# A change to a kernel

A Trainium2 kernel in raw Bass. Each change is traced through the code before it is run; then its result is given, and at the end why.

## The inputs

From the reference program:

~~~python
D_MODEL = 1024
BATCH = 1
SEQ = 512
DEPTH = 2
LRU_WIDTH = D_MODEL
LRU_BLOCKS = 8
LRU_BLOCK = LRU_WIDTH // LRU_BLOCKS
CONV_WIDTH = 4
LRU_C = 8.0
FOX_HEADS = 16
FOX_HEAD_DIM = D_MODEL // FOX_HEADS
FOX_WIDTH = FOX_HEADS * FOX_HEAD_DIM
FOX_BLOCK = 128
MLSTM_HEADS = 8
MLSTM_HEAD_DIM = D_MODEL // MLSTM_HEADS
MLSTM_WIDTH = MLSTM_HEADS * MLSTM_HEAD_DIM
MLSTM_CHUNK = 64
N_BRANCHES = 3
PEER_HEADS = 8
PEER_TOPK = 16
N_KEYS = 128
N_EXPERTS = N_KEYS * N_KEYS
PEER_QDIM = 256
PEER_HALF = PEER_QDIM // 2
PEER_BLOCK = 64
NORM_EPS = 1e-6
IN_SIZES = (LRU_WIDTH, 3 * FOX_WIDTH, FOX_HEADS, 3 * MLSTM_WIDTH, 2 * MLSTM_HEADS, MLSTM_WIDTH, N_BRANCHES * D_MODEL)
IN_COLS = LRU_WIDTH + 3 * FOX_WIDTH + FOX_HEADS + 3 * MLSTM_WIDTH + 2 * MLSTM_HEADS + MLSTM_WIDTH + N_BRANCHES * D_MODEL
kernel_name = 'hybrid_rglru_fox_mlstm_peer'
~~~

The reference program's inputs, by name, type and shape:

~~~text
x: float32 [1, 512, 1024]
norm1_w: float32 [2, 1024]
w_in: float32 [2, 1024, 11296]
lru_conv_w: float32 [2, 4, 1024]
lru_conv_b: float32 [2, 1024]
lru_wa: float32 [2, 8, 128, 128]
lru_ba: float32 [2, 1024]
lru_wx: float32 [2, 8, 128, 128]
lru_bx: float32 [2, 1024]
lru_lambda: float32 [2, 1024]
fox_fgate_b: float32 [2, 16]
mlstm_igate_b: float32 [2, 8]
mlstm_fgate_b: float32 [2, 8]
mlstm_norm_w: float32 [2, 1024]
merge_gate_b: float32 [2, 3072]
w_br_lru: float32 [2, 1024, 1024]
w_br_fox: float32 [2, 1024, 1024]
w_br_mlstm: float32 [2, 1024, 1024]
w_out: float32 [2, 1024, 1024]
norm2_w: float32 [2, 1024]
peer_wq: float32 [2, 1024, 2048]
peer_subkeys1: float32 [2, 128, 128]
peer_subkeys2: float32 [2, 128, 128]
peer_u: float32 [2, 16384, 1024]
peer_v: float32 [2, 16384, 1024]
final_norm_w: float32 [1024]
~~~

## The kernel

This version passes the check below. Parts that the changes do not touch are left out, as marked.

~~~python
from contextlib import ExitStack
from itertools import chain
import concourse.bass as bass
from concourse import mybir
import numpy as np
F32 = mybir.dt.float32
F32R = mybir.dt.float32r
I32 = mybir.dt.int32
U32 = mybir.dt.uint32
ALU = mybir.AluOpType
ACT = mybir.ActivationFunctionType
AX = mybir.AxisListType
ds = bass.ds
P = 128
SEQ = 512
D = 1024
DEPTH = 2
TT = SEQ // P
KC = D // P
EPS = 1e-6
FOX_H, FOX_D = 16, 64
ML_H, ML_D = 8, 128
CONV = 4
TOPK = 16
N_KEYS = 128
# ... lines 26 to 53 left out
SPILLED = NCHUNK // 4 - KEPT
# ... lines 55 to 57 left out
AHEAD_IN = dict(FQ=12, MB=24, MQ=12, MC=16)
AHEAD_AT = {p: sum(list(AHEAD_IN.values())[:n]) for n, p in enumerate(AHEAD_IN)}
# ... lines 60 to 64 left out
ROUNDS = dict(LRU=2, FZ=1, FV=2, MA=4, FQ=3, MV=2, MB=4, MO=2, MQ=4, MC=4, OUT=2, WQ=4, UE=NCHUNK // 4, VE=NCHUNK // 4)
NROUND = sum(ROUNDS.values())
ROUND0 = {p: sum(list(ROUNDS.values())[:n]) for n, p in enumerate(ROUNDS)}
NSTREAM = 4 * ROUND0["UE"]
# ... lines 69 to 90 left out
def fox_round(i):
    return ("FQ", i - 1) if i else ("FZ", 0)
class Count:
    def __init__(self, sem, plan, credit=0):
        self.sem, self.plan, self.credit, self.start = sem, plan, credit, {}
        n = 0
        for phase, (iters, per) in plan.items():
            self.start[phase] = n
            n += iters * per
        self.total = n
    def at(self, L, phase, i, n):
        return L * self.total + i * self.plan[phase][1] + (self.start[phase] + n + self.credit)
class Chain:
    def __init__(self, eng, count, L, phase, i):
        self.eng, self.count, self.where, self.n = eng, count, (L, phase, i), 0
    def step(self, ins):
        ins.then_inc(self.count.sem, 1)
        self.n += 1
    def wait(self):
        self.eng.wait_ge(self.count.sem, self.count.at(*self.where, self.n))
    def close(self):
# ... lines 112 to 131 stand in the diff
for _i in range(4):
    _next = _i < 3
    FILLS[6] += [f"num{_i}0", f"num{_i}1"] + [f"G{_i + 1}0", f"G{_i + 1}1"] * _next
# ... lines 135 to 137 left out
def build(nc, x_in, w_stream, w_lru, pvec, nrows, fnorm, u_tab, v_tab, out):
# ... lines 139 to 141 left out
    with ExitStack() as ctx:
        def sb(name, shape, dt=F32):
            return ctx.enter_context(nc.sbuf_tensor(name, shape, dt))
        def sem(name):
            return ctx.enter_context(nc.semaphore(name))
        bank = [ctx.enter_context(nc.psum_tensor(f"bank{b}", [P, SEQ], F32)) for b in range(2)]
# ... lines 148 to 156 left out
        att_at = nc.sbuf_base
        att = sb("att", [P, 8192])
# ... lines 159 to 173 left out
        pv = sb("pv", [P, PV_KEPT])
        nwb = sb("nwb", [P, D])
        yT = big[:, 0:KC, :]
        merged = big[:, KC:2 * KC, :]
# ... lines 178 to 189 stand in the diff
        q_scale = sb("q_scale", [P, 2])
        inv = sb("inv", [P, P])
        mask_q = sb("mask_q", [P, P])
        mask_k = sb("mask_k", [P, P])
# ... lines 194 to 199 stand in the diff
        nsp = sb("nsp", [P, KC])
        hnw = sb("hnw", [P, KC])
        lp = sb("lp", [P, 3, KC])
        first_expert = sb("first_expert", [P, 1])
# ... lines 204 to 212 left out
        row_parts = sb("row_parts", [P, 2, SEQ], F32R)
        sel = sb("sel", [P, 4, P], F32R)
        gst_all = nc.alloc_sbuf_tensor_at("gst", [P, 4 * ND], F32, offset=row_parts_at)
        gcol = sb("gcol", [P, TT, ML_H])
# ... lines 217 to 222 left out
        gt = [att[:, 6656 + j * SEQ:6656 + (j + 1) * SEQ] for j in range(2)]
        mtmp = att[:, 7680:7680 + SEQ]
        xc = [merged[:, 0:4, :], yT[:, 4:8, :]]
        R = merged[:, 4:8, :]
# ... lines 227 to 236 stand in the diff
        gb = att[:, 4096:4608]
        gdm = att[:, 4608:5120].rearrange("p (s n) -> p s n", s=4)
        em = att[:, 5120:6144].rearrange("p (a n) -> p a n", a=2)
        hh = att[:, 6144:7168].rearrange("p (a n) -> p a n", a=2)
# ... lines 241 to 298 left out
        pool_step = sem("pool_step")
# ... lines 300 to 305 left out
        proj_done = sem("proj_done")
# ... lines 307 to 318 left out
        out_ready = sem("out_ready")
        waits_taken = sem("waits_taken")
# ... lines 321 to 328 stand in the diff
        filled = {4 + b: Count(sem(f"filled{4 + b}"), {p: n for p, n in work[b].items() if p not in ("ACC", "N1", "N2")}) for b in range(4)}
        one = lambda *names: {n: (1, 1) for n in names}
        layer_done = Count(sem("layer_done"), one("L"), 1)
        each_tile = dict(N1=(1, TT), N2=(1, TT))
        square_done = Count(sem("square_done"), dict(N1=(1, 2 * TT), N2=(1, 2 * TT)))
# ... lines 334 to 337 left out
        xt_filled = Count(sem("xt_filled"), dict(N1=(1, KC), N2=(1, KC)))
# ... lines 339 to 351 left out
        hn_ready = Count(sem("hn_ready"), one("N2"))
        zexp_in = Count(sem("zexp_in"), one("P", "G"))
        zexp_out = Count(sem("zexp_out"), one("P", "G"))
        rows_ready = Count(sem("rows_ready"), dict(G=(1, 3)))
# ... lines 356 to 359 left out
        ea_ready = Count(sem("ea_ready"), dict(LRU=(2, 2)))
        q_ready = Count(sem("q_ready"), dict(LRU=(2, 1)))
# ... lines 362 to 370 stand in the diff
        wts_ready = Count(sem("wts_ready"), dict(MQ=(4, 8)))
        values_centred = Count(sem("values_centred"), dict(MB=(4, 1)), 1)
# ... lines 373 to 379 left out
        best_done = Count(sem("best_done"), dict(WQ=(4, 1)), 1)
        wsm_in = Count(sem("wsm_in"), dict(T=(TT, 1)))
        wsm_out = Count(sem("wsm_out"), dict(T=(TT, 1)))
# ... lines 383 to 391 left out
        dve_step = Count(sem("dve_step"), dict(
            P=(1, 17), GE=(1, 1), LRU=(1, 32), G=(1, 22), FQ=(4, 16), MB=(4, 1), MQ=(4, 6),
            WQ=(3, 82)))
# ... lines 395 to 398 left out
        def stand(eng):
            eng.sem_inc(waits_taken, 1)
# ... lines 401 to 406 left out
        def sums_of(count, L, what, p, i):
            first = int(what in "GM")
# ... lines 409 to 414 left out
        def drnd(L, phase, i):
            return L * NDRAIN + i + DRAIN0[phase]
        def slots_done(L, phase, i, n):
            return 4 * rnd(L, phase, i) + (n + 4)
# ... lines 419 to 424 left out
        def _(sp):
# ... lines 426 to 453 left out
            def ahead_load(L, n, b, to=None):
                src = u_tab[ds(L * N_KEYS * N_KEYS + P * n + 4 * TURN0 * P, P), :].rearrange("(e a) d -> a e d", a=32)
                to = ahead_raw[b] if to is None else to
# ... lines 457 to 464 left out
            def single_rounds(L, ph, r0):
                first, count = AHEAD_AT[ph], AHEAD_IN[ph]
# ... lines 467 to 506 left out
            def query_round(L, i):
                for s in range(4):
                    sp.wait_ge(proj_done, slots_done(L, "WQ", i, s - 3))
                    src = w_stream[L * NSTREAM + (4 * i + (4 * ROUND0["WQ"] + s))].rearrange("(k b) n -> b k n", b=32)
# ... lines 511 to 513 left out
            def load_expert(L, i, s):
                src = u_tab[ds(L * N_KEYS * N_KEYS + 4 * P * i + s * P, P), :].rearrange("(e a) d -> a e d", a=32)
# ... lines 516 to 543 left out
            def load_weights(i, q):
                sp.dma_start(win[q].rearrange("p b i t -> p b (i t)"),
                             w_spill[0:NB - 1, :, ds(4 * WB * i, 4 * WB)].rearrange("b p n -> p b n")).then_inc(w_loaded[q], 16)
            load_params(0)
            with sp.Fori(0, DEPTH) as L:
                sp.wait_ge(layer_done.sem, layer_done.at(L, "L", 0, 0))
                sp.dma_start(wgate, pvec[L][:, PV_KEPT:PV]).then_inc(wgate_ready, 16)
                load_round(L, 0, lambda s: w_stream[L * NSTREAM + s], 2, params_of_half(L))
                with sp.Fori(1, ROUND0["FZ"]) as r:
                    load_round(L, r, lambda s: w_stream[L * NSTREAM + (4 * r + s)])
                load_round(L, ROUND0["FZ"], lambda s: w_stream[L * NSTREAM + (4 * (ROUND0["FQ"] - 1) + s)])
# ... lines 555 to 561 stand in the diff
                with sp.Fori(ROUND0["MQ"], ROUND0["MQ"] + 2) as r:
                    stream_round(L, r)
                single_rounds(L, "MQ", ROUND0["MQ"] + 2)
# ... lines 565 to 603 left out
                sp.wait_ge(chosen.sem, chosen.at(L, "T", DENSE - 1, 1))
# ... lines 605 to 650 left out
        def _(pool):
# ... lines 652 to 669 left out
                nc.gpsimd.memset(starts[:, n:n + 1], float(STARTS[n])).then_inc(starts_ready, 1)
            pool.wait_ge(consts_ready, 5)
            nc.gpsimd.affine_select(out=q_scale[:, 0:1], in_=q_scale[:, 0:1], compare_op=ALU.is_ge, fill=0.0,
# ... lines 673 to 679 stand in the diff
                stand(pool)
                nc.gpsimd.indirect_dma_start(
# ... lines 682 to 684 left out
            def expert_low(L, r, s):
                pool.wait_ge(hi_done.sem, hi_done.at(L, "UE", r, s + 1))
                src = raw[s] if isinstance(r, int) and turned_ahead(r) else ring[2 + s % 2]
# ... lines 688 to 701 left out
            def split_round(L, ph, i, slots=range(4)):
                for s in slots:
                    if ph == "WQ":
                        pool.wait_ge(wq_ready[s], 64 * (ROUNDS["WQ"] * L + i) + 64)
                    else:
                        pool.wait_ge(w_ready[s], loaded(L, ph, i))
                    pool.wait_ge(proj_done, slots_done(L, ph, i, s - 1))
                    split_parts(s % 2, ring[s][:, :], D, L, ph, i, s)
            def split_rounds(L, ph):
                with pool.Fori(0, ROUNDS[ph]) as i:
                    split_round(L, ph, i)
            with pool.Fori(0, DEPTH) as L:
# ... lines 714 to 716 left out
                nc.gpsimd.memset(row_parts[:, :, :].bitcast(F32), 0.0).then_inc(rows_clear, 1)
                pool.wait_ge(wgate_ready, 16 * L + 16)
                pool.wait_ge(proj_done, slots_done(L, "LRU", 0, 0))
                split_parts(1, wgate, KC * GATES, L, "G", 0, 0)
                split_round(L, "LRU", 0, (0,))
                pool.wait_ge(filled[4].sem, filled[4].at(L, "G", 0, 1))
# ... lines 723 to 742 stand in the diff
                def gate_rows(i):
                    for n, at in enumerate((G_AT, M_AT)):
                        nc.gpsimd.tensor_copy(sel[:, 2 * n:2 * n + 2, :], ident[:, at + 2 * i:at + 2 * i + 2]
                                              .unsqueeze(2).to_broadcast([P, 2, P])).then_inc(sel_ready.sem, 1)
                split_round(L, "MQ", 0, (0, 1))
                pool.wait_ge(filled[7].sem, filled[7].at(L, "MQ", 0, 0))
                pool.wait_ge(filled[6].sem, filled[6].at(L, "MQ", 0, 0))
# ... lines 750 to 752 left out
                for i in range(1, 4):
                    pool.wait_ge(filled[6].sem, sums(filled, L, f"G{i - 1}1"))
# ... lines 755 to 771 left out
                        pool.wait_ge(eidx_ready.sem, eidx_ready.at(L, "T", 0, 2))
# ... lines 773 to 782 left out
        def _(pe):
# ... lines 784 to 786 left out
            def fill_wait(b, L, ph, i, n):
                pe.wait_ge(drained[b].sem, drained[b].at(L, ph, i, n))
# ... lines 789 to 899 left out
            with pe.Fori(0, DEPTH) as L:
                turn_tokens(L, "N1")
                pe.wait_ge(split_ready.sem, split_ready.at(L, "G", 0, 1))
# ... lines 903 to 908 left out
                        pe.wait_ge(drained_sem[s], drnd(L, "LRU", i) + 2)
# ... lines 910 to 927 left out
                merge(L, "MA", y_hi_lru, ("LRU", 0, 2))
                pe.wait_ge(rows_ready.sem, rows_ready.at(L, "G", 0, 3))
                fill_wait(7, L, "COLS", 0, 0)
                stand(pe)
# ... lines 932 to 966 stand in the diff
                                                         pr[:, u % 2, kb * P:(kb + 1) * P], ident[:, :])
                            mm.then_inc(filled[6].sem, 1)
                            n6 += 1
                        elif kind == "V":
                            pe.wait_ge(drained_sem[6], drained[6].at(L, "FQ", i, u + 1))
                            fill_wait(7, L, "FQ", i, n7)
# ... lines 973 to 1005 left out
                        pe.wait_ge(drained_sem[s], drnd(L, "MQ", i) + 2)
# ... lines 1007 to 1019 left out
                                pe.wait_ge(wts_ready.sem, wts_ready.at(L, "MQ", i, 4 * p + s + 1))
# ... lines 1021 to 1026 left out
                    pe.wait_ge(ready.sem, ready.at(L, "MQ", i, p + 1))
# ... lines 1028 to 1033 left out
                        pe.wait_ge(sel_ready.sem, sel_ready.at(L, "MQ", 0, 2))
# ... lines 1035 to 1037 left out
                for i in range(4):
                    if i < 3:
                        beside = project_beside(L, "MQ", i + 1, x_parts(xl_mix), 6)
                        share = [4, 2, 2, 2, 2, 2, 2]
                    else:
                        beside = project_beside(L, "MC", 0, x_parts(xl_mix), 6, range(2))
                        share = [4, 1, 1, 1, 1, 0, 0]
                    def dense():
# ... lines 1046 to 1057 left out
                        pe.wait_ge(sel_ready.sem, sel_ready.at(L, "MQ", i + 1, 2))
# ... lines 1059 to 1082 left out
                    pe.wait_ge(y_lo_ready.sem, y_lo_ready.at(L, "MQ", 2, 1))
# ... lines 1084 to 1087 left out
                    pe.wait_ge(y_lo_ready.sem, y_lo_ready.at(L, "MQ", 3, 1))
                    for s in range(2):
                        terms(s, (KC - 2,))
                    pe.wait_ge(y7_lo_ready.sem, y7_lo_ready.at(L, "MQ", 0, 1))
# ... lines 1092 to 1111 left out
                        pe.wait_ge(drained_sem[s], drnd(L, "WQ", i) + 2)
# ... lines 1113 to 1139 left out
                    pe.wait_ge(chosen.sem, chosen.at(L, "T", d, 1))
                    if d == 0:
                        pe.wait_ge(drained_sem[6], drained[6].at(L, "WQ", ROUNDS["WQ"] - 1, 1))
# ... lines 1143 to 1187 left out
                def last_values(i, s):
# ... lines 1189 to 1200 left out
                    mm.then_inc(proj_done, 1)
                last = ROUNDS["VE"] - 1
# ... lines 1203 to 1208 left out
                for s in range(3):
                    expert_values(last, s, False, False)
# ... lines 1211 to 1218 stand in the diff
                nc.scalar.activation(junk[:, 2 * t + h, :], x[:, t, h * SEQ:(h + 1) * SEQ], ACT.Square, scale=D ** -0.5,
                                     accum_out=stat[:, 4 + h, t:t + 1]).then_inc(square_done.sem, 1)
# ... lines 1221 to 1245 left out
                        act.wait_ge(drained_sem[b], drained[b].at(L, "N1", 0, 0))
# ... lines 1247 to 1254 left out
            def proj_wait(L, ph, i, s):
                act.wait_ge(proj_done, slots_done(L, ph, i, s + 1))
# ... lines 1257 to 1261 left out
                act.wait_ge(lru_done.sem, lru_done.at(L, "LRU", i, 1))
# ... lines 1263 to 1269 left out
            def merged_high(L, i):
                act.wait_ge(merged_ready.sem, merged_ready.at(L, "MC", i, 2))
                nc.scalar.copy(m_hi[:, ds(2 * i, 2), :], merged[:, ds(2 * i, 2), :]).then_inc(y_hi_ready.sem, 1)
# ... lines 1273 to 1278 left out
            with act.Fori(0, DEPTH) as L:
                act.wait_ge(layer_done.sem, layer_done.at(L, "L", 0, 0))
                token_factors(L, "N1", values_there(L))
                evac_norm(L, "N1")
                def exponential(ph, tile):
# ... lines 1284 to 1299 stand in the diff
                    nc.scalar.activation(xc[i][:, s, :], bank[s][:, :], ACT.Identity, scale=pcol("conv_w", (CONV - 1) * KC + k),
                                         bias=pcol("conv_b", k)).then_inc(tap_ready.sem, 1)
# ... lines 1302 to 1305 left out
                            act.wait_ge(filled[b].sem, filled[b].at(L, "LRU", i, s // 2 + 1))
# ... lines 1307 to 1310 left out
                    act.wait_ge(la_ready.sem, la_ready.at(L, "LRU", i, 1))
                    if i == 1:
                        act.wait_ge(th_free.sem, th_free.at(L, "LRU", 0, 1))
                    nc.scalar.activation(TH[:, :, :], R, ACT.Tanh).then_inc(ea_ready.sem, 1)
                def decay_exp(i):
                    act.wait_ge(lru_done.sem, lru_done.at(L, "LRU", i, 0))
                    nc.scalar.activation(A, R, ACT.Exp).then_inc(ea_ready.sem, 1)
                def decay_root(i):
                    act.wait_ge(q_ready.sem, q_ready.at(L, "LRU", i, 1))
                    nc.scalar.activation(TH[:, :, :], TH[:, :, :], ACT.Sqrt, scale=-0.25).then_inc(sq_ready.sem, 1)
# ... lines 1321 to 1329 left out
                decay_exp(0)
                last_tap(1, 2)
# ... lines 1332 to 1343 stand in the diff
                values(L, "FV", 0)
                lru_high(L, 1)
                values(L, "FV", 1)
                for j in range(2):
# ... lines 1348 to 1368 stand in the diff
                        if kind == "V":
                            act.wait_ge(filled[7].sem, filled[7].at(L, "FQ", i, n7 + 1))
                            act.wait_ge(rinv_ready.sem, rinv_ready.at(L, "FQ", i, u + 1))
# ... lines 1372 to 1375 left out
                        if kind == "Y":
                            act.wait_ge(filled[7].sem, filled[7].at(L, "FQ", i, n7 + 1))
                            nc.scalar.copy(yT[:, 2 * i + u, :], bank[7][:, :]).then_inc(drained_sem[7], 1)
                            n7 += 1
                            act.wait_ge(drained_sem[7], drained[7].at(L, "FQ", i, n7))
                            if i == 3 and u == 0:
# ... lines 1382 to 1400 stand in the diff
                with act.Fori(0, 2) as i:
                    for s in range(4):
                        proj_wait(L, "MO", i, s)
                        nc.scalar.activation(og[:, 4 * i + s, :], bank[s][:, :], ACT.Tanh, scale=0.5)\
                            .then_inc(drained_sem[s], 1)
                def query_key(i, s):
                    proj_wait(L, "MQ", i, s)
                    nc.scalar.activation(qk[:, s, :], bank[s][:, :], ACT.Copy, scale=ML_D ** -0.5 if s % 2 == 1 else 1.0)\
                        .then_inc(drained_sem[s], 1)
                def decay_row(i, p):
                    act.wait_ge(filled[6].sem, sums(filled, L, f"G{i}{p}"))
                    if p:
                        act.wait_ge(dec_ready.sem, dec_ready.at(L, "MQ", i, TT))
                    nc.scalar.copy(gb, bank[6][:, :]).then_inc(drained_sem[6], 1)
                def decays(i, p):
                    act.wait_ge(drained_sem[6], sums(drained, L, f"G{i}{p}"))
                    act.wait_ge(gdm_ready.sem, gdm_ready.at(L, "MQ", i, p + 1))
                    for k in range(TT):
                        gs = gcol[:, k, 2 * i + p:2 * i + p + 1]
                        if k < TT - 1:
                            nc.scalar.activation(E[:, p, k, P:SEQ - k * P], gb[:, (k + 1) * P:], ACT.Exp,
                                                 scale=-1.0, bias=gs)
# ... lines 1423 to 1431 left out
                    act.wait_ge(ml_y.sem, ml_y.at(L, "MQ", i, p) - 1)
# ... lines 1433 to 1444 left out
                    act.wait_ge(ml_y.sem, ml_y.at(L, "MQ", i, 2))
# ... lines 1446 to 1486 left out
                act.wait_ge(ml_y.sem, ml_y.at(L, "MQ", 3, 1))
                nc.scalar.copy(y_hi[:, 6, :], yT[:, 6, :]).then_inc(y_hi_ready.sem, 1)
                act.wait_ge(ml_y.sem, ml_y.at(L, "MQ", 3, 2))
# ... lines 1490 to 1511 left out
                        act.wait_ge(filled[4 + s].sem, filled[4 + s].at(L, "WQ", i, 1))
                        if s == 0:
                            act.wait_ge(best_done.sem, best_done.at(L, "WQ", i, 0))
# ... lines 1515 to 1517 left out
                    act.wait_ge(wsm_in.sem, wsm_in.at(L, "T", t, 1))
# ... lines 1519 to 1597 left out
                act.wait_ge(g_used.sem, g_used.at(L, "V", 0, 0))
# ... lines 1599 to 1603 left out
        def _(dve):
# ... lines 1605 to 1615 left out
                dve.wait_ge(square_done.sem, square_done.at(L, ph, 0, 2 * k + 2 if ph == "N1" else TT + k + 1))
# ... lines 1617 to 1708 left out
            with dve.Fori(0, DEPTH) as L:
# ... lines 1710 to 1718 left out
                dve.wait_ge(zexp_out.sem, zexp_out.at(L, "P", 0, 1))
# ... lines 1720 to 1727 left out
                dve.wait_ge(filled[4].sem, filled[4].at(L, "G", 0, 1))
# ... lines 1729 to 1734 left out
                def conv(i, s):
                    k = 4 * i + s
                    dve.wait_ge(tap_ready.sem, tap_ready.at(L, "LRU", i, s + 1))
                    for back in range(1, CONV):
                        ins = V.scalar_tensor_tensor(out=xc[i][:, s, back:], in0=bank[s][:, 0:SEQ - back],
# ... lines 1740 to 1746 left out
                def decay(i):
                    for s in range(4):
                        b = 4 + 2 * (s % 2)
                        dve.wait_ge(drained_sem[b], drained[b].at(L, "LRU", i, s // 2 + 1))
                        ins = V.tensor_scalar(R[:, s, :], R[:, s, :], 1.0, nsp[:, 4 * i + s:4 * i + s + 1], ALU.add, ALU.mult)
# ... lines 1752 to 1755 left out
                    dve.wait_ge(drained_sem[5], drained[5].at(L, "LRU", i, 2))
                    dve.wait_ge(drained_sem[7], drained[7].at(L, "LRU", i, 2))
                    for s in range(4):
                        dve.wait_ge(drained_sem[s], drnd(L, "LRU", i) + 2)
                    ins = V.scalar_tensor_tensor(out=TI[i], in0=TI[i], scalar=1.0, in1=xc[i], op0=ALU.add, op1=ALU.mult)
# ... lines 1761 to 1765 left out
                    dve.wait_ge(ea_ready.sem, ea_ready.at(L, "LRU", i, 2))
# ... lines 1767 to 1770 left out
                def recur(i):
                    dve.wait_ge(sq_ready.sem, sq_ready.at(L, "LRU", i, 1))
                    if i == 0:
                        dve.wait_ge(xc_free.sem, xc_free.at(L, "LRU", 0, 1))
                        V.tensor_tensor(TI[i], TI[i], TH[:, :, :], ALU.mult).then_inc(th_free.sem, 1)
                        dve.wait_ge(th_free.sem, th_free.at(L, "LRU", 0, 1))
# ... lines 1777 to 1779 left out
                    for s in range(4):
                        ins = V.tensor_tensor_scan(yT[:, 4 * i + s, :], A[:, s, :], TI[i][:, s, :], 0.0, ALU.mult, ALU.add)
# ... lines 1782 to 1786 left out
                    dve.wait_ge(y_hi_ready.sem, y_hi_ready.at(L, "LRU", i, 1))
# ... lines 1788 to 1806 left out
                def gate_sums():
# ... lines 1808 to 1812 left out
                    dve.wait_ge(zexp_out.sem, zexp_out.at(L, "G", 0, 1))
# ... lines 1814 to 1823 left out
                    dve.wait_ge(drained_sem[4], drained[4].at(L, "G", 0, 1))
# ... lines 1825 to 1839 left out
                    for at, n, row in split_rows:
                        V.tensor_tensor(row_parts[at:at + n, 1, :], row, row_parts[at:at + n, 0, :].bitcast(F32), ALU.subtract)\
                            .then_inc(rows_ready.sem, 1)
# ... lines 1843 to 1846 left out
                for i, pieces in enumerate((10, 10, 5)):
                    if i == 0:
                        next(row_work)
                    merge_round(L, "MA", i)
                    for _ in range(pieces):
# ... lines 1852 to 1886 stand in the diff
                    c.close()
                scores_and_roots(0, first=True)
                with dve.Fori(1, 3) as i:
# ... lines 1890 to 1921 left out
                    dve.wait_ge(drained_sem[6], summed(drained, "G", p, i))
# ... lines 1923 to 1929 left out
                        dve.wait_ge(filled[b].sem, filled[b].at(L, "MQ", i, 2 * p + s // 2 + 1))
                        dve.wait_ge(dec_ready.sem, dec_ready.at(L, "MQ", i, 4 * p + s + 1))
                        V.tensor_tensor(E[:, p, s, 0:n], bank[b][:, 0:n], E[:, p, s, 0:n], ALU.mult)\
                            .then_inc(drained_sem[b], 1)
                        dve.wait_ge(drained_sem[b], drained[b].at(L, "MQ", i, 2 * p + s // 2 + 1))
# ... lines 1935 to 1944 left out
                    dve.wait_ge(dsq_ready.sem, dsq_ready.at(L, "MQ", i, p + 1))
# ... lines 1946 to 1949 left out
                    dve.wait_ge(dev_ready.sem, dev_ready.at(L, "MQ", i, p + 1))
# ... lines 1951 to 1956 left out
                def heads(c, i):
# ... lines 1958 to 1985 left out
                    dve.wait_ge(y_hi_ready.sem, y_hi_ready.at(L, "MQ", 3, 1))
                    V.tensor_tensor(y_lo[:, 6, :], yT[:, 6, :], y_hi[:, 6, :].bitcast(F32), ALU.subtract)\
                        .then_inc(y_lo_ready.sem, 1)
                    dve.wait_ge(y7_hi_ready.sem, y7_hi_ready.at(L, "MQ", 0, 1))
# ... lines 1990 to 2066 left out
                LAST = ROUNDS["WQ"] - 1
# ... lines 2068 to 2080 left out
                        dve.wait_ge(drained_sem[4 + s], drained[4 + s].at(L, "WQ", i, 1))
# ... lines 2082 to 2173 left out
                    dve.wait_ge(wsm_out.sem, wsm_out.at(L, "T", (0, 2, 3, 1)[t], 1))
# ... lines 2175 to 2182 left out
                        dve.wait_ge(gact_ready.sem, gact_ready.at(L, "V", 0, 1))
# ... lines 2184 to 2396 left out
~~~

## The check

Each version is built for the chip and then run in the instruction-level simulator with its race detector on. The run must end, and the outputs must be finite and agree with the reference within bounds. A version can fail by a data race, a semaphore race, a deadlock, NaN or inf, wrong values, a read of memory that it has not written, or a refusal by the build. The simulator fills memory that was never written with NaN and refuses most reads of bytes that still belong to an earlier tile.

## Change 1, to the kernel above

~~~diff
--- before.py
+++ after.py
@@ -112,20 +112,17 @@
         want = self.count.plan[self.where[1]][1]
         assert self.n == want, f"{self.where[1]}: {self.n} steps, {want} planned"
 def fox_steps():
-    seq = [("C", 0)]
+    seq = []
     for k in range(16 + 3):
+        if 2 <= k < 18:
+            seq.append(("T", k - 2))
         if k < 16:
             seq.append(("S", k))
-        if k % 4 == 2 and k < 13:
-            seq.append(("C", k // 4 + 1))
-        if 2 <= k < 18:
-            seq.append(("T", k - 2))
         if k >= 3:
             seq.append(("V", k - 3))
             if (k - 3) % 8 == 7:
                 seq.append(("Y", (k - 3) // 8))
     return seq
-LAST_C = [n for n, (kind, _) in enumerate(e for e in fox_steps() if e[0] in "CVY") if kind == "C"][-1]
 def fox_beside():
     return [kind in "STV" for kind, _ in fox_steps()]
 FILLS = {6: ["G00", "G01"], 7: ["M00", "M01"]}
@@ -178,12 +175,17 @@
         bflat = big[:, :, :].rearrange("p a n -> p (a n)")
         v_sb = vg[:, 0:KC, :].rearrange("p (t a) c -> p t (a c)", t=TT)
         og = vg[:, KC:2 * KC, :]
+        qk_at = nc.sbuf_base
         qk = sb("qk", [P, 4, SEQ])
+        fox_more_at = nc.sbuf_base
         fox_more = sb("fox_more", [P, 2, SEQ])
-        fox_proj = [att[:, 4608:4608 + 4 * SEQ].rearrange("p (a n) -> p a n", a=4), qk]
-        fox_second = [fox_more, att[:, 6656:6656 + 2 * SEQ].rearrange("p (a n) -> p a n", a=2)]
-        fox_q = [[[fox_proj[z][:, 2 * pp, :], fox_second[z][:, pp, :]] for pp in range(2)] for z in range(2)]
-        fox_k = [[fox_proj[z][:, 2 * pp + 1, :] for pp in range(2)] for z in range(2)]
+        fox_raw = [att[:, 4608 + s * SEQ:4608 + s * SEQ + SEQ] for s in range(4)]
+        def fox_tiles(name, at):
+            return nc.alloc_sbuf_tensor_at(name, [P, 2, SEQ], F32R, offset=at)
+        fox_q = [[fox_tiles("fox_q00", qk_at), fox_tiles("fox_q01", qk_at + 8 * SEQ)],
+                 [fox_tiles("fox_q10", att_at + 4 * 3072), fox_tiles("fox_q11", att_at + 4 * 4608)]]
+        fox_k = [[fox_tiles("fox_k00", fox_more_at), fox_tiles("fox_k01", att_at)],
+                 [fox_tiles("fox_k10", att_at + 4 * 6656), fox_tiles("fox_k11", att_at + 4 * 5632)]]
         ident = sb("ident", [P, P])
         scaled_id = dict(N1=[hn[:, t, D - P:D] for t in range(TT)], N2=[att[:, 6656 + t * P:6656 + t * P + P] for t in range(TT)])
         ones = sb("ones", [P, P])
@@ -194,6 +196,7 @@
         iota_i = sb("iota_i", [P, TOPK], I32)
         iota_f = sb("iota_f", [P, TOPK])
         starts = sb("starts", [P, TOPK])
+        of_head = sb("of_head", [P, FOX_H])
         stat = sb("stat", [P, 6, TT])
         nwc = sb("nwc", [P, 2, KC])
         hb = sb("hb", [P, 5 * KC])
@@ -227,10 +230,8 @@
         TI = [og[:, 0:4, :], merged[:, 0:4, :]]
         A = og[:, 4:8, :]
         TH = qk
-        sc = att[:, 0:1024].rearrange("p (a n) -> p a n", a=2)
         pr = att[:, 1024:2048].rearrange("p (a n) -> p a n", a=2)
         pT = att[:, 2048:3072].rearrange("p (a n) -> p a n", a=2)
-        cb = att[:, 3072:4096].rearrange("p (a n) -> p a n", a=2)
         ytok = att[:, 4096:4608].rearrange("p (t n) -> p t n", t=TT)
         nmax, rsum, rinv = (floor[:, 0, 16 * n:16 * n + 16] for n in range(3))
         E = att[:, 0:4096].rearrange("p (a s n) -> p a s n", a=2, s=4)
@@ -321,8 +322,8 @@
         final_step = sem("final_step")
         drained_sem = [sem(f"drained{b}") for b in range(8)]
         drained = [Count(drained_sem[s], {p: (n, 1) for p, n in DRAINS.items()}, 1) for s in range(4)]
-        work = [dict(N1=(1, 1), G=(1, int(b == 0)), LRU=(2, 2), COLS=(1, int(b == 3)),
-                     FQ=(4, (8, 8, 16, 22)[b]), MQ=(4, (4, 4, 4, 6)[b]), N2=(1, 1), WQ=(4, 1),
+        work = [dict(N1=(1, 1), G=(1, int(b == 0)), LRU=(2, 2), COLS=(1, 2 * int(b == 3)),
+                     FQ=(4, (8, 8, 16, 18)[b]), MQ=(4, (4, 4, 4, 6)[b]), N2=(1, 1), WQ=(4, 1),
                      UT=(DENSE, int(b == 2)), UW=(WROUNDS, 2 * int(b < 2)), ACC=(1, 1))
                 for b in range(4)]
         drained += [Count(drained_sem[4 + b], {p: n for p, n in work[b].items() if p != "UT"}, 1) for b in range(4)]
@@ -362,9 +363,12 @@
         sq_ready = Count(sem("sq_ready"), dict(LRU=(2, 1)))
         lru_done = Count(sem("lru_done"), dict(LRU=(2, 1)), 1)
         merged_ready = Count(sem("merged_ready"), dict(MB=(4, 2), MC=(4, 2)), 1)
-        sel_ready = Count(sem("sel_ready"), dict(FQ=(4, 1), MQ=(4, 2)))
+        sel_ready = Count(sem("sel_ready"), dict(MQ=(4, 2)))
+        fox_high = [Count(sem(f"fox_high{pp}"), dict(FQ=(3, 2))) for pp in range(2)]
+        fox_first_high = Count(sem("fox_first_high"), dict(FQ=(1, 5)))
+        fox_first_low = Count(sem("fox_first_low"), dict(FQ=(1, 4)))
+        fox_sums_ready = Count(sem("fox_sums_ready"), dict(FQ=(1, 1)))
         srow_ready = Count(sem("srow_ready"), dict(FQ=(4, 16)))
-        prob_ready = Count(sem("prob_ready"), dict(FQ=(4, 16)), 2)
         rinv_ready = Count(sem("rinv_ready"), dict(FQ=(4, 16)))
         gdm_ready = Count(sem("gdm_ready"), dict(MQ=(4, 2)))
         dec_ready = Count(sem("dec_ready"), dict(MQ=(4, 8)))
@@ -555,7 +559,7 @@
                 with sp.Fori(ROUND0["FV"], ROUND0["FQ"]) as r:
                     load_round(L, r, lambda s: w_stream[L * NSTREAM + (4 * r + (s - 4))])
                 stream_round(L, ROUND0["FQ"])
-                sp.wait_ge(filled[7].sem, filled[7].at(L, "COLS", 0, 1))
+                sp.wait_ge(filled[7].sem, filled[7].at(L, "COLS", 0, 2))
                 single_rounds(L, "FQ", ROUND0["FQ"] + 1)
                 ahead_rounds(L, ROUND0["MB"], AHEAD_AT["MB"], AHEAD_IN["MB"])
                 ahead_store(L, AHEAD_AT["MQ"] - 1, 1)
@@ -673,7 +677,11 @@
                                     base=FOX_D - 1, pattern=[[0, 1]], channel_multiplier=-1).then_inc(pool_step, 1)
             nc.gpsimd.affine_select(out=q_scale[:, 1:2], in_=q_scale[:, 1:2], compare_op=ALU.is_ge, fill=0.0,
                                     base=-FOX_D, pattern=[[0, 1]], channel_multiplier=1).then_inc(pool_step, 1)
-            pool.wait_ge(pool_step, 10)
+            for hp, at in enumerate((FOX_D + ML_H, ML_H)):
+                of_half = lambda a: a.rearrange("p (n z) -> p z n", z=2)[:, hp, :]
+                nc.gpsimd.tensor_tensor(of_half(of_head[:, :]), of_half(ident[:, at:at + FOX_H]),
+                                        of_half(ident[:, at + 32:at + 32 + FOX_H]), ALU.add).then_inc(pool_step, 1)
+            pool.wait_ge(pool_step, 12)
             def gather(L, table, n):
                 if n >= NG:
                     pool.wait_ge(g_used.sem, g_used.at(L, "U", 0, n - NG + 1))
@@ -723,20 +731,10 @@
                 stand(pool)
                 split_round(L, "LRU", 0, (1, 2, 3))
                 split_round(L, "LRU", 1)
-                def forget_rows(i):
-                    nc.gpsimd.tensor_copy(sel[:, :, :], ident[:, ds(4 * i + ML_H, 4)]
-                                          .unsqueeze(2).to_broadcast([P, 4, P])).then_inc(sel_ready.sem, 1)
                 split_round(L, "FZ", 0)
-                pool.wait_ge(xt_filled.sem, xt_filled.at(L, "N1", 0, 1))
-                stand(pool)
-                forget_rows(0)
                 split_rounds(L, "FV")
                 split_rounds(L, "MA")
-                with pool.Fori(0, 3) as i:
-                    split_round(L, "FQ", i)
-                    pool.wait_ge(filled[7].sem, filled[7].at(L, "FQ", i, LAST_C + 1))
-                    stand(pool)
-                    forget_rows(i + 1)
+                split_rounds(L, "FQ")
                 split_rounds(L, "MV")
                 split_rounds(L, "MB")
                 split_rounds(L, "MO")
@@ -932,35 +930,33 @@
                 for t in range(TT):
                     mm = nc.tensor.transpose(bank[7][:, t * ML_H:(t + 1) * ML_H], g_row[:, t * P:(t + 1) * P],
                                              ident[0:ML_H, 0:ML_H])
-                mm.then_inc(filled[7].sem, 1)
+                    if t % 2:
+                        mm.then_inc(filled[7].sem, 1)
                 for i in range(4):
                     if i < 3:
                         beside = project_beside(L, "FQ", i, x_parts(xl_mix), 2)
                     else:
                         beside = tokens_beside(L, "MV", 0, of_tile(xT), xl_of_tile, 2)
-                    pe.wait_ge(sel_ready.sem, sel_ready.at(L, "FQ", i, 1))
                     n6 = n7 = 0
                     for (kind, u), dense in zip(fox_steps(), fox_beside()):
                         t, h = u % 4, u // 4
                         b = 4 + u % 2
-                        if kind == "C":
-                            fill_wait(7, L, "FQ", i, n7)
-                            for part in range(2):
-                                mm = nc.tensor.matmul(bank[7][:, :], sel[:, u, :], row_parts[:, part, :],
-                                                      start=(part == 0), stop=(part == 1))
-                            mm.then_inc(filled[7].sem, 1)
-                            n7 += 1
-                        elif kind == "S":
+                        if kind == "S":
                             pp, hp = h // 2, h % 2
-                            if u in (0, 8):
+                            if i == 0 and t == 0:
+                                pe.wait_ge(fox_first_low.sem, fox_first_low.at(L, "FQ", 0, (1, 2, 4, 4)[h]))
+                                if h == 3:
+                                    pe.wait_ge(fox_sums_ready.sem, fox_sums_ready.at(L, "FQ", 0, 1))
+                            elif u in (0, 8):
                                 for s in (2 * pp, 2 * pp + 1):
                                     pe.wait_ge(drained_sem[s], drnd(L, *fox_round(i)) + 2)
                             fill_wait(b, L, "FQ", i, u // 2)
-                            nc.tensor.matmul(bank[b][:, 0:(t + 1) * P], fox_q[i % 2][pp][hp][:, t * P:(t + 1) * P],
-                                             fox_k[i % 2][pp][:, 0:(t + 1) * P], start=True, stop=True)\
-                                .then_inc(filled[b].sem, 1)
+                            for a in range(2):
+                                mm = nc.tensor.matmul(bank[b][:, 0:(t + 1) * P], fox_q[pp][hp][:, a, t * P:(t + 1) * P],
+                                                      fox_k[pp][hp][:, a, 0:(t + 1) * P], start=(a == 0), stop=(a == 1))
+                            mm.then_inc(filled[b].sem, 1)
                         elif kind == "T":
-                            pe.wait_ge(prob_ready.sem, prob_ready.at(L, "FQ", i, u + 1))
+                            fill_wait(b, L, "FQ", i, u // 2 + 1)
                             fill_wait(6, L, "FQ", i, n6)
                             for kb in range(t + 1):
                                 mm = nc.tensor.transpose(bank[6][:, kb * P:(kb + 1) * P],
@@ -1211,8 +1207,7 @@
                 last_values(last, 3)
         @block.scalar
         def _(act):
-            act.sem_inc(prob_ready.sem, 2)
-            act.wait_ge(pool_step, 10)
+            act.wait_ge(pool_step, 12)
             for stored in g_stored + w_stored + ahead_stored:
                 act.sem_inc(stored, 16)
             def square_half(t, h):
@@ -1284,16 +1279,61 @@
                     act.wait_ge(zexp_in.sem, zexp_in.at(L, ph, 0, 1))
                     nc.scalar.activation(tile, tile, ACT.Exp).then_inc(zexp_out.sem, 1)
                 exponential("P", lp[:, 0, :])
+                def fox_first(s):
+                    proj_wait(L, "FZ", 0, s)
+                    nc.scalar.activation(fox_raw[s], bank[s][:, :], ACT.Copy, scale=1.0 if s % 2 else FOX_D ** -0.5)\
+                        .then_inc(drained_sem[s], 1)
+                def fox_query_high(i, pp, hp, src, scale):
+                    own, other = slice(64 * hp, 64 * hp + 64), slice(64 - 64 * hp, 128 - 64 * hp)
+                    h = 4 * i + 2 * pp + hp
+                    nc.scalar.activation(fox_q[pp][hp][own, :, :], src[own, :].unsqueeze(1).to_broadcast([64, 2, SEQ]),
+                                         ACT.Copy, scale=scale)
+                    return nc.scalar.copy(fox_q[pp][hp][other, 1, :], of_head[other, h:h + 1].to_broadcast([64, SEQ]))
+                def fox_key_high(pp, hp, src):
+                    own, other = slice(64 * hp, 64 * hp + 64), slice(64 - 64 * hp, 128 - 64 * hp)
+                    nc.scalar.copy(fox_k[pp][hp][own, 0, :], src[own, :])
+                    return nc.scalar.copy(fox_k[pp][hp][other, 0, :], src[own, :])
+                def fox_sums(pp, hp):
+                    for part in range(2):
+                        at = 64 - 64 * hp + 32 * part
+                        ins = nc.scalar.activation(fox_k[pp][hp][at:at + 32, 1, :], row_parts[0:32, part, :].bitcast(F32),
+                                                   ACT.Copy, scale=-1.0)
+                    return ins
                 def fox_query_key(i, s):
-                    proj_wait(L, *fox_round(i), s)
-                    if s % 2:
-                        nc.scalar.copy(fox_k[i % 2][s // 2], bank[s][:, :]).then_inc(drained_sem[s], 1)
+                    pp = s // 2
+                    proj_wait(L, "FQ", i - 1, s)
+                    for hp in range(2):
+                        ins = fox_key_high(pp, hp, bank[s]) if s % 2 else fox_query_high(i, pp, hp, bank[s], FOX_D ** -0.5)
+                    ins.then_inc(fox_high[pp].sem, 1)
+                def fox_first_pair(n):
+                    if n == 0:
+                        act.wait_ge(rows_ready.sem, rows_ready.at(L, "G", 0, 3))
+                        stand(act)
+                        fox_query_high(0, 0, 0, fox_raw[0], 1.0)
+                        ins = fox_query_high(0, 0, 1, fox_raw[0], 1.0)
+                    elif n == 1:
+                        fox_sums(0, 0)
+                        ins = fox_key_high(0, 0, fox_raw[1])
+                    elif n == 2:
+                        act.wait_ge(proj_done, slots_done(L, "MA", 3, 4))
+                        stand(act)
+                        fox_sums(0, 1)
+                        ins = fox_key_high(0, 1, fox_raw[1])
+                    elif n == 3:
+                        act.wait_ge(fox_first_low.sem, fox_first_low.at(L, "FQ", 0, 2))
+                        for j in range(2):
+                            act.wait_ge(drained_sem[2 + j], drnd(L, "MA", 3) + 2)
+                        stand(act)
+                        fox_sums(1, 0)
+                        fox_query_high(0, 1, 0, fox_raw[2], 1.0)
+                        ins = fox_query_high(0, 1, 1, fox_raw[2], 1.0)
                     else:
-                        if i == 1:
-                            act.wait_ge(drained_sem[2 + s // 2], drnd(L, "MA", 3) + 2)
-                        nc.scalar.activation(fox_q[i % 2][s // 2][0], bank[s][:, :], ACT.Copy, scale=q_scale[:, 0:1])
-                        nc.scalar.activation(fox_q[i % 2][s // 2][1], bank[s][:, :], ACT.Copy, scale=q_scale[:, 1:2])\
-                            .then_inc(drained_sem[s], 1)
+                        act.wait_ge(fox_first_low.sem, fox_first_low.at(L, "FQ", 0, 3))
+                        stand(act)
+                        fox_key_high(1, 0, fox_raw[3])
+                        ins = fox_key_high(1, 1, fox_raw[3])
+                    ins.then_inc(fox_first_high.sem, 1)
+                    stand(act)
                 def last_tap(i, s):
                     k = 4 * i + s
                     proj_wait(L, "LRU", i, s)
@@ -1332,12 +1372,12 @@
                 last_tap(1, 3)
                 decay_root(0)
                 for s in range(2):
-                    fox_query_key(0, s)
+                    fox_first(s)
                 act.wait_ge(xc_free.sem, xc_free.at(L, "LRU", 0, 1))
                 lru_gates(1, range(4))
                 lru_high(L, 0)
                 for s in range(2, 4):
-                    fox_query_key(0, s)
+                    fox_first(s)
                 decay_tanh(1)
                 decay_exp(1)
                 decay_root(1)
@@ -1348,21 +1388,21 @@
                     gate(L, "MA", 0, 0, j)
                 exponential("G", rows[:, 1, :])
                 merge_gates(L, "MA", 0, 1)
-                act.wait_ge(filled[7].sem, filled[7].at(L, "COLS", 0, 1))
-                nc.scalar.copy(gcol[:, :, :], bank[7][:, 0:TT * ML_H].rearrange("p (t n) -> p t n", t=TT))\
-                    .then_inc(drained_sem[7], 1)
+                for n in range(3):
+                    fox_first_pair(n)
+                for z in range(2):
+                    act.wait_ge(filled[7].sem, filled[7].at(L, "COLS", 0, z + 1))
+                    nc.scalar.copy(gcol[:, 2 * z:2 * z + 2, :],
+                                   bank[7][:, 2 * z * ML_H:(2 * z + 2) * ML_H].rearrange("p (t n) -> p t n", t=2))\
+                        .then_inc(drained_sem[7], 1)
                 for i in range(4):
-                    n7 = beside = 0
+                    n7 = 0
                     todo = []
-                    for (kind, u), dense in zip(fox_steps(), fox_beside()):
+                    for kind, u in fox_steps():
                         t, h = u % 4, u // 4
                         n = (t + 1) * P
                         if kind == "S":
                             todo.append(u)
-                        if kind == "C":
-                            act.wait_ge(filled[7].sem, filled[7].at(L, "FQ", i, n7 + 1))
-                            nc.scalar.copy(cb[:, u % 2, :], bank[7][:, :]).then_inc(drained_sem[7], 1)
-                            n7 += 1
                         if kind == "T":
                             act.wait_ge(filled[6].sem, filled[6].at(L, "FQ", i, u + 1))
                             nc.scalar.copy(pT[:, u % 2, 0:n], bank[6][:, 0:n]).then_inc(drained_sem[6], 1)
@@ -1382,19 +1422,27 @@
                                 act.wait_ge(ahead_done, AHEAD * L + AHEAD_IN["FQ"])
                             nc.scalar.copy(y_hi[:, ds(2 * i + u, 1), :], yT[:, ds(2 * i + u, 1), :])\
                                 .then_inc(y_hi_ready.sem, 1)
-                        if todo and (kind == "V" or (kind == "T" and u == 0) or (kind == "S" and u < 2)):
+                        if todo and (kind == "V" or (kind == "S" and u < 3)):
                             e = todo.pop(0)
                             ne = (e % 4 + 1) * P
                             act.wait_ge(srow_ready.sem, srow_ready.at(L, "FQ", i, e + 1))
-                            nc.scalar.activation(pr[:, e % 2, 0:ne], sc[:, e % 2, 0:ne], ACT.Exp,
+                            nc.scalar.activation(pr[:, e % 2, 0:ne], bank[4 + e % 2][:, 0:ne], ACT.Exp,
                                                  bias=nmax[:, e:e + 1], accum_out=rsum[:, e:e + 1])\
-                                .then_inc(prob_ready.sem, 1)
-                        beside += dense
-                        if i < 3 and dense and beside % 12 == 1 and beside > 1:
-                            fox_query_key(i + 1, beside // 12 - 1)
+                                .then_inc(drained_sem[4 + e % 2], 1)
+                        if kind == "V" and u in (0, 2):
+                            if i == 0:
+                                fox_first_pair(3 + u // 2)
+                            else:
+                                fox_query_key(i, 2 + u // 2)
+                        if kind == "V" and u == 6 and i == 0:
+                            act.wait_ge(fox_first_low.sem, fox_first_low.at(L, "FQ", 0, 4))
+                            fox_sums(1, 1).then_inc(fox_sums_ready.sem, 1)
+                        if kind == "V" and u in (5, 7) and i < 3:
+                            if u == 5:
+                                act.wait_ge(filled[5].sem, filled[5].at(L, "FQ", i, 4))
+                            fox_query_key(i + 1, (u - 5) // 2)
                     assert not todo
-                    if i < 3:
-                        fox_query_key(i + 1, 3)
+                    stand(act)
                 values(L, "MV", 0)
                 values(L, "MV", 1)
                 merge_gates(L, "MB", 1)
@@ -1852,35 +1900,53 @@
                         next(row_work, None)
                 for _ in row_work:
                     pass
+                def fox_low(s, hp, src, scale):
+                    pp = s // 2
+                    own, other = slice(64 * hp, 64 * hp + 64), slice(64 - 64 * hp, 128 - 64 * hp)
+                    if s % 2:
+                        to, hi = fox_k[pp][hp][own, 1, :], fox_k[pp][hp][own, 0, :]
+                    else:
+                        to, hi = fox_q[pp][hp][other, 0, :], fox_q[pp][hp][own, 0, :]
+                    return V.scalar_tensor_tensor(out=to, in0=src[own, :], scalar=scale, in1=hi.bitcast(F32),
+                                                  op0=ALU.mult, op1=ALU.subtract)
+                def fox_first_lows(n):
+                    dve.wait_ge(fox_first_high.sem, fox_first_high.at(L, "FQ", 0, n + 1))
+                    s, heads = ((0, (0, 1)), (1, (0,)), (1, (1,)), (2, (0, 1)), (3, (0, 1)))[n]
+                    for hp in heads:
+                        ins = fox_low(s, hp, fox_raw[s], 1.0)
+                    if n:
+                        ins.then_inc(fox_first_low.sem, 1)
+                def fox_low_part(i, s):
+                    dve.wait_ge(fox_high[s // 2].sem, fox_high[s // 2].at(L, "FQ", i - 1, s % 2 + 1))
+                    fox_low(s, 0, bank[s], 1.0 if s % 2 else FOX_D ** -0.5)
+                    fox_low(s, 1, bank[s], 1.0 if s % 2 else FOX_D ** -0.5).then_inc(drained_sem[s], 1)
+                fox_first_lows(0)
+                fox_first_lows(1)
                 merge_round(L, "MA", 3)
+                fox_first_lows(2)
                 def scores_and_roots(i, first=False, last=False):
                     c = Chain(dve, dve_step, L, "FQ", i)
-                    cn = 0
-                    n7 = {}
-                    count = 0
-                    for kind, u in fox_steps():
-                        if kind in "CVY":
-                            count += 1
-                            n7[kind, u] = count
                     for u in range(17):
                         if u < 16:
-                            t, h = u % 4, u // 4
                             b, n = 4 + u % 2, (u % 4 + 1) * P
-                            if t == 0:
-                                dve.wait_ge(drained_sem[7], drained[7].at(L, "FQ", i, n7["C", h]))
                             dve.wait_ge(filled[b].sem, filled[b].at(L, "FQ", i, u // 2 + 1))
-                            dve.wait_ge(prob_ready.sem, prob_ready.at(L, "FQ", i, u) - 1)
-                            V.tensor_tensor(sc[:, u % 2, 0:n], bank[b][:, 0:n], cb[:, h % 2, 0:n], ALU.subtract)\
-                                .then_inc(drained_sem[b], 1)
-                            dve.wait_ge(drained_sem[b], drained[b].at(L, "FQ", i, u // 2 + 1))
-                            diag = sc[:, u % 2, n - P:n]
+                            diag = bank[b][:, n - P:n]
                             c.step(V.tensor_tensor(diag, diag, mask_q[:, :], ALU.add))
                             c.wait()
-                            V.tensor_reduce(nmax[:, u:u + 1], sc[:, u % 2, 0:n], AX.X, ALU.max, negate=True)\
+                            V.tensor_reduce(nmax[:, u:u + 1], bank[b][:, 0:n], AX.X, ALU.max, negate=True)\
                                 .then_inc(srow_ready.sem, 1)
                         if u >= 1:
-                            dve.wait_ge(prob_ready.sem, prob_ready.at(L, "FQ", i, u))
+                            b = 4 + (u - 1) % 2
+                            dve.wait_ge(drained_sem[b], drained[b].at(L, "FQ", i, (u - 1) // 2 + 1))
                             V.reciprocal(rinv[:, u - 1:u], rsum[:, u - 1:u]).then_inc(rinv_ready.sem, 1)
+                        if u in (4, 6):
+                            s = 2 + (u - 4) // 2
+                            if first:
+                                fox_first_lows(s + 1)
+                            else:
+                                fox_low_part(i, s)
+                        if u in (9, 11) and not last:
+                            fox_low_part(i + 1, (u - 9) // 2)
                         if u % 4 == 3 and (u > 3 and not last or u == 3 and not first):
                             turn_single(L, "FQ", i if u > 3 else i - 1, u // 4 - 1 if u > 3 else 3)
                     low_part(L, "FQ", i, y_lo, yT, y_hi, 2)
~~~

### Trace

**1. Hunks in order.**
- `fox_steps`: "C" goes, T precedes S; `LAST_C` goes.
- Tiles: `fox_raw` on att 4608..6656; F32R `fox_q`/`fox_k` on `qk`, `fox_more` and att.
- `of_head` added; `sc`, `cb` removed.
- `work`: COLS on bank 7 becomes 2, FQ 22 becomes 18.
- Semaphores: `prob_ready` out; `fox_high`, `fox_first_high`, `fox_first_low`, `fox_sums_ready` in; `sel_ready` loses FQ.
- SP: COLS wait becomes 2.
- Pool: two `of_head` adds, `pool_step` 12; `forget_rows` and its waits removed.
- PE: COLS transposes increment twice; S is two matmuls; T waits on `drained`.
- ACT: `pool_step` 12, high parts and sums, exp directly from bank 4/5, two-part `gcol` copy.
- DVE: low parts, mask and max in PSUM.

**2. `fox_steps` and the exp queue.** k=0: S0; k=1: S1; k=2: T0,S2; k=3: T1,S3,V0; k=18: V15,Y1. Pops come at S0, S1, S2, then one at each V: V0 pops 3 and V12 pops 15. That is 16 pops, so `assert not todo` holds. V(16)+Y(2)=18 matches the plan for bank 7.

**3. Banks 4 and 5.** Is S2 able to overwrite scores 0? PE runs T0 first, with `fill_wait(b, L, "FQ", i, u // 2 + 1)`, which needs exp 0. S2 then waits for index 1, the same value. Exp 2 overwrites `pr[:,0]`, and ACT has by then waited for `filled[6]` of T0. The mask add writes `bank[b]` in fp32 and `c.wait()` precedes the reduce; exp waits for `srow_ready` e+1, raised by the reduce. DVE is out of the bank before ACT enters. The last trip, u=16, waits for bank 5 index 8, which exp 15 supplies. `dve_step` takes 16 steps, as planned.

**4. Tile overlaps.** Each F32R tile is 4096 bytes a partition, and `8 * SEQ` = 4096, so q00 and q01 fill `qk` exactly. In att: k01 0..1024, pr and pT 1024..3072, q10 3072..4096, ytok 4096..4608, q11 4608..5632, k11 5632..6656, k10 6656..7680. q11 covers raw 0 and 1; k11 covers raw 2 and 3. Are raw values destroyed early? Pair 3 writes q11 after `fox_first_low` 2, when raw 0 and 1 have had their last reads. Pair 4 writes k11 part 0 (raw 2) after value 3, when DVE is done with raw 2. The low of slot 3 for hp=1 writes raw 3 partitions 64..127 in place, element by element. `fox_sums(1, 1)` writes partitions 0..63 of raw 3 only after value 4. No early destruction.

**5. Operand values.** For hp=0, a=0 gives q_hi·k_hi on own and q_lo·k_hi on other; a=1 gives q_hi·k_lo and `of_head`·(−row parts). `at`=72 for hp=0 selects partition 72+h, which is row 8+h of part 0 placed at 64; +32 selects part 1 at 96. For hp=1, `at`=8 selects 8+h. The old selector was `ident[:, ds(4*i+ML_H,4)]`, the same row 8+h. `row_parts` is memset on Pool, so the unused rows are zero or real. Both DVE SBUF inputs in `fox_low` start at the same partition, hence the same quadrant.

**6. First-round handshake.** ACT pairs 0 and 1 need only `rows_ready`; DVE lows 0 and 1 follow before merge 3. Pair 2 waits for the MA 3 projections; PE issues those in `merge` ahead of COLS. Low counts are 1,2,3,4 because n=0 has no increment. PE asks for 1,2,4,4 at heads 0..3. Head 2 (S8) needs DVE u=6, which needs ACT V2 at k=5; all are earlier than S8. Sums for head 3 come at V6, k=9, before S12 at k=12. No cycle.

**7. Later rounds.** `fox_query_key(i+1, 0)` at V5 waits for `filled[5]` index 4, meaning S7, so pair-0 tiles are free. DVE at u=9 waits for `fox_high[0]`, raised after exp 8. Slot 1 follows at V7 and u=11. Pair 1 is rewritten at V0/V2 of the next trip, after S15. PE's wait on `drained_sem` at u=0 and 8 is met by DVE's `fox_low_part`, so both readers of the bank are finished. `fox_high` receives 2 per round over three rounds, as planned.

**8. Removed selector waits.** FQ no longer reads `sel`; `gate_rows` still writes it for MQ. In FQ the `row_parts` reader is now ACT, which waits `rows_ready` 3. The Pool wait of 12 equals ten former increments plus two adds. Apart from ACT's wait of 12, other waits on `pool_step` are left out.

**9. COLS on bank 7.** PE now issues
`nc.tensor.transpose(bank[7][:, t * ML_H:(t + 1) * ML_H], ...)` for t=0..3 with `if t % 2: mm.then_inc(filled[7].sem, 1)`.
The first increment fires when t=1 completes. PE has no wait between t=1 and t=2, so t=2 and t=3 follow at once and write columns 16..31 of bank 7. ACT with z=0 waits `filled[7].at(L, "COLS", 0, 1)`, then reads `bank[7][:, 0:16]`. Is anything holding ACT until t=3 ends? Its preceding waits are `rows_ready` 3, MA 3 `proj_done` and the zexp/gate waits. PE itself waits for `rows_ready` 3 before COLS, and the MA projections precede COLS in PE's queue. None of them comes from t=2 or t=3.

The columns are disjoint, but the bank is the same and both accesses span all partitions. The Trainium skill's PSUM page says that two engines in one bank and quadrant collide even on disjoint columns, and that guarding must be by bank and quadrant, not by address. The previous code had one increment after the last transpose and one copy, which closed this. The counts (2 filled, 2 drained, SP waiting for 2) balance, so no hang hides it.

**10. Other pairs on a bank.** V and Y on bank 7 start through `fill_wait(7, L, "FQ", 0, 0)`, which includes both COLS drains. No further unguarded pair was found.

**11. Weighing.** The values and waits of the new fox path hold up. The one fault is in COLS: PE writes for t=2,3 against ACT's first `gcol` copy, unordered on every schedule and met in layer 0 before the FQ loop. The expected failure is a PSUM bank conflict reported as a race. The residual doubt is whether the detector treats disjoint columns as a conflict.

Verdict before the run: it fails with a data race (chance of passing: 14 in 100).

### Result

The version failed with a data race.

~~~text
PsumBankConflict: PSUM bank conflict (core 0): Activation READ(bank7) and the earlier PE WRITE(bank7) both use PSUM bank 7, partitions 0-31, and nothing orders them: the earlier instruction is PE instruction #940 and engine Activation is only synchronized with PE instructions through #938.
Prior Instruction I-9806 :  PE Matmult out=[dt.float32@bank7_set+24:[[512, 128], [1, 8]]] in=[dt.float32@ident_set:[[128, 8], [1, 8]], dt.float32@vg_set+7552:[[8192, 8], [1, 128]]] start_tensor_calc=True stop_tensor_calc=True is_transpose=True tile_size=(32, 128) tile_position=(0, 0)  update:S[filled7]++1
Current Instruction I-15387 : ACT TensorCopy wait:S[filled7]>=R[Activation_tmp_15384] out=[dt.float32@gcol_set:[[32, 128], [1, 16]]] in=[dt.float32@bank7_set:[[512, 128], [1, 16]]]  update:S[drained7]++1
~~~

## Trying a fix

Step 9 found this fault. PE #940 is the `t=2` transpose, writing bank 7 from offset 24 or 16 by view; ACT's `z=0` copy reads 16 columns, synchronized only through #938, `t=1`. Both ACT copies need the second `filled7` count.

~~~diff
--- before.py
+++ after.py
@@ -1392,5 +1392,5 @@
                     fox_first_pair(n)
                 for z in range(2):
-                    act.wait_ge(filled[7].sem, filled[7].at(L, "COLS", 0, z + 1))
+                    act.wait_ge(filled[7].sem, filled[7].at(L, "COLS", 0, 2))
                     nc.scalar.copy(gcol[:, 2 * z:2 * z + 2, :],
                                    bank[7][:, 2 * z * ML_H:(2 * z + 2) * ML_H].rearrange("p (t n) -> p t n", t=2))\
~~~

The second COLS increment sits on the `t=3` transpose, so both copies follow every PE write of the bank. The two fills and two drains still match the plan, and PE reuses bank 7 only after both drains. Nothing before `t=3` waits for a COLS drain of this layer, so no cycle arises. The remaining risk is a fault in the new fox path that this early stop hid. Chance of passing: 87 in 100.

The patched version deadlocked.

~~~text
DeadlockException: Deadlock detected!
simulate(): machine quiescent with 11 timeline(s) still parked — deadlock:
  Core 0: PE waits for ACT, ACT waits for PE.
  The program has branches, so an instruction said to be still to come may never run.
  Core 0: PE is stuck at I-11136 (Matmult, kernel.py:859): drained2 (Sem161) is 13 and must be >= 14. ACT I-15258 (Activation, kernel.py:1284) adds 1 on each pass of its loop, and ACT is stuck in that loop at I-16228; 56 more instructions would add to it.
  Core 0: ACT is stuck at I-16228 (TensorCopy, kernel.py:1408): filled6 (Sem169) is 54 and must be >= 55. PE I-9203 (Matmult, kernel.py:911) adds 1 on each pass of its loop, and PE is stuck in that loop at I-11136; 87 more instructions would add to it.
[cut]
~~~

### A second try, on top of the first

The bank conflict is gone; a deadlock it hid now shows. Four LRU counts plus `16 * 3 + 3` give ACT's `filled6` 55: T2 of trip 3. PE wants `drained2` 14 and has 13, likely its first MV write of bank 2, because `tokens_beside` likely uses every bank early. The missing drain is likely slot 2 of `FQ` round 2. The change moved it into DVE's `u == 4`, which waits for S4; PE issues S4 after T2, so the drain needs PE to pass first. Formerly ACT drained all four slots before trip 3. The repair drains slots 2 and 3 independently of trip 3's scores, so both halves move ahead of that trip. Trips 1 and 2 reach bank 2 later, in slot order, and keep their places.

~~~diff
--- before.py
+++ after.py
@@ -1399,4 +1399,7 @@
                     n7 = 0
                     todo = []
+                    if i == 3:
+                        for s in (2, 3):
+                            fox_query_key(i, s)
                     for kind, u in fox_steps():
                         t, h = u % 4, u // 4
@@ -1433,5 +1436,5 @@
                             if i == 0:
                                 fox_first_pair(3 + u // 2)
-                            else:
+                            elif i < 3:
                                 fox_query_key(i, 2 + u // 2)
                         if kind == "V" and u == 6 and i == 0:
@@ -1926,4 +1929,7 @@
                 fox_first_lows(2)
                 def scores_and_roots(i, first=False, last=False):
+                    if last:
+                        for s in (2, 3):
+                            fox_low_part(i, s)
                     c = Chain(dve, dve_step, L, "FQ", i)
                     for u in range(17):
@@ -1944,5 +1950,5 @@
                             if first:
                                 fox_first_lows(s + 1)
-                            else:
+                            elif not last:
                                 fox_low_part(i, s)
                         if u in (9, 11) and not last:
~~~

ACT has passed T15 of trip 2, which follows S15, so the pair-1 tiles are free. Both drains then need only finished projections and each other's semaphores, and PE can enter MV. Slot order and all counts stay the same. The risks are that the left-out call for trip 3 does not pass `last=True`, that the unseen MV order needs more, or that a later fault was hidden. Chance of passing: 80 in 100.

The patched version passed the check.

The run confirms that both faults are gone in the simulator; it was not run on a chip. The patch cures them by real order and gives up two overlaps: the first `gcol` copy with later transposes, and trip 3's spread drains. Try 1's "is the `t=2` transpose" is false: offset 24 is `3 * ML_H`, so t=3. Try 2 guessed at the left-out `tokens_beside` and `project_beside`; its four hunks were tested only together.

## Why change 1 failed

For COLS, the deciding rule comes from the first message and the Trainium skill's PSUM page: two engines are kept apart by bank and quadrant, and disjoint columns do not help. Before the change, a single increment after the last transpose and a single copy protected these lines.

The second fault has another rule. A drain that frees a bank must not wait for work which the producer queues behind its own write to that bank. Before the change, ACT drained all four slots before trip 3 began, with no help from that trip's scores.

On a chip, COLS could do harm too if the accesses overlap in time, though this is not run. The PSUM page reports `PSUM_COLLISION` and wrong read data for overlapping TensorE writes and ScalarE reads in one bank and quadrant.

The trace in hindsight. The forecast of a data race was right, and step 9 decided it.

The result settles step 11's doubt: disjoint columns of one bank do count as a conflict. Its statement that the waits of the new fox path hold up, with COLS as the one fault, did not survive the first try, which deadlocked in trip 3. The values are not in doubt, since the patched version passed with the value formulas unchanged.

Step 6 rested on the left-out body of `merge` for the claim that PE issues the MA projections ahead of COLS. Step 7 did not walk the last trip, i=3, where PE's side work becomes `tokens_beside`. It matched PE's waits at u=0 and 8 with DVE's `fox_low_part`, but not the waits of that side work. `tokens_beside` and the drain plan `DRAINS` are not printed, so the order of banks, and the reading of the missing fourteenth `drained2` count as slot 2 of `FQ` round 2, are inferred from the deadlock message and from the pass of the patched version.

To carry over. When one PSUM evacuation is split into parts with an increment each, check whether the producer keeps writing the same bank and quadrant after the early increment; separate columns do not make the early read safe. When a drain moves later, walk the last trip too, where other work may want the bank sooner.
